# A change to a kernel

A Trainium2 kernel in Tile. Each change is traced through the code before it is run; then its result is given, and at the end why.

## The inputs

From the reference program:

~~~python
D_MODEL = 1024
BATCH = 1
SEQ = 256
DEPTH = 2
N_MIXERS = 2
N_HGRN_LAYERS = (DEPTH + 1) // 2
N_DSA_LAYERS = DEPTH // 2
HGRN_EXPAND = 128
HGRN_HEADS = D_MODEL // HGRN_EXPAND
HGRN_DK = HGRN_EXPAND
HGRN_DV = D_MODEL // HGRN_HEADS
HGRN_CHUNK = 32
ATT_HEADS = 16
ATT_HEAD_DIM = D_MODEL // ATT_HEADS
ATT_KV_HEADS = 2
ATT_GROUP = ATT_HEADS // ATT_KV_HEADS
IDX_HEADS = 8
IDX_HEAD_DIM = 64
TOPK_MAX = 256
Q_BLOCK = 128
DSA_SPLITS = (ATT_HEADS * ATT_HEAD_DIM, ATT_KV_HEADS * ATT_HEAD_DIM, ATT_KV_HEADS * ATT_HEAD_DIM,
              IDX_HEADS * IDX_HEAD_DIM, IDX_HEAD_DIM, IDX_HEADS)
DSA_IN_WIDTH = sum(DSA_SPLITS)
REL_BUCKETS = 32
REL_MAX_DIST = 128
D_FF = 2816
CONV_WIDTH = 3
EPS = 1e-6
NEG_BIG = -1e30
TINY = 1e-30
N_EVEN = (DEPTH + 1) // 2
N_ODD = DEPTH // 2
N_NORMS = 6
D_FF_2 = ((8 * D_MODEL // 3 + 127) // 128) * 128
FFN_RES = 0.5
SB_HEADS = 8
SB_HEAD_DIM = 64
SB_WIDTH = SB_HEADS * SB_HEAD_DIM
SB_BLOCK = 128
CONV_CH = D_MODEL // 2
def setup_inputs(seed=0):
    out = dict(first_inputs(seed))
    for name, value in second_inputs(seed + 1).items():
        if name != "x":
            out[name + "_2"] = value
    return out
def setup_inputs(seed=0):
    import zlib
    import numpy as np
    out = dict(_drawn_inputs(seed))
    spreads = {}
    factors = {'gla_b_gate_2': 8.0}
    for name, (base, spread) in spreads.items():
        noise = np.random.default_rng([zlib.crc32(name.encode()), seed]).standard_normal(out[name].shape)
        drawn = base * np.exp(spread * noise) if base else spread * noise
        out[name] = __import__('jax').numpy.asarray(drawn.astype(out[name].dtype))
    for name, factor in factors.items():
        out[name] = (out[name] * factor).astype(out[name].dtype)
    return out
~~~

## The kernel

This version passes the check below. Parts that the changes do not touch are left out, as marked.

~~~python
from contextlib import ExitStack
import numpy as np
import concourse.bass as bass
import concourse.tile as tile
from concourse import mybir
from concourse._compat import with_exitstack
F32 = mybir.dt.float32
F32R = mybir.dt.float32r
I32 = mybir.dt.int32
AF = mybir.ActivationFunctionType
OP = mybir.AluOpType
AX = mybir.AxisListType
PSUM = bass.MemoryType.PSUM
D = 1024
T = 256
# ... lines 16 to 26 left out
def _param_cols():
    off = 0
    for name, n in (
# ... lines 30 to 32 left out
        ("conv_dw_w_2", 124), ("conv_dw_b_2", 4), ("conv_ln_g_2", 4), ("conv_ln_b_2", 4),
# ... lines 34 to 39 left out
class Weights:
    def __init__(self, nc, ctx, tc, chunks, raw_bufs=3, bufs=4, ahead=3):
        self.nc = nc
        self.chunks = chunks
        self.raw_pool = ctx.enter_context(tc.tile_pool(name="wraw", bufs=raw_bufs))
        self.pool = ctx.enter_context(tc.tile_pool(name="wsplit", bufs=bufs))
        self.raw_bufs = raw_bufs
        self.ahead = ahead
        self.raw = {}
# ... lines 49 to 52 left out
        self.pool_cols = 0
# ... lines 54 to 58 left out
            t = self.raw_pool.tile([128, CW], F32, tag="raw", name=f"raw{c}")
# ... lines 60 to 62 left out
    def _queue(self):
# ... lines 64 to 67 left out
        while self.n_raw <= c:
            self._load()
        hi = self.pool.tile([128, CW], F32R, tag="whi", name=f"whi{c}")
        lo = self.pool.tile([128, CW], F32R, tag="wlo", name=f"wlo{c}")
        self.out[c] = (hi, lo)
        for i in range(2):
            self.pieces.append((c, i))
    def _low(self):
        if not self.open:
            return
        (c, i, pool_cols), self.open = self.open, None
        nc = self.nc
        hi, lo = self.out[c]
        raw = self.raw[c]
        n = self.chunks[c].shape[-1] // 2
        a = i * n
        if pool_cols and n > pool_cols:
            b = a + pool_cols
            nc.gpsimd.tensor_tensor(lo[:, a:b], raw[:, a:b], hi[:, a:b].bitcast(F32), OP.subtract)
            a = b
        b = (i + 1) * n
        nc.vector.tensor_tensor(lo[:, a:b], raw[:, a:b], hi[:, a:b].bitcast(F32), OP.subtract)
        if i == 1:
            self.raw.pop(c)
            self._load()
    def piece(self):
        if not self.pieces:
            return
        self._low()
        c, i = self.pieces.pop(0)
        n = self.chunks[c].shape[-1] // 2
        s = slice(i * n, (i + 1) * n)
        self.nc.scalar.activation(self.out[c][0][:, s], self.raw[c][:, s], AF.Copy)
        self.open = (c, i, self.pool_cols)
    def flush(self, low=False):
        while self.pieces:
            self.piece()
        if low:
            self._low()
    def catch_up(self):
        while self.pieces and self.pieces[0][0] <= self.pos + 1:
            self.piece()
        self._low()
    def start(self):
        for c in range(self.raw_bufs):
            t = self.raw[c] = self.raw_pool.tile([128, CW], F32, tag="raw", name=f"raw{c}")
            for s in (slice(0, CW // 2), slice(CW // 2, CW)) if c == 0 else (slice(0, CW),):
                self.nc.sync.dma_start(t[:, s], self.chunks[c][:, s])
                yield
        self.n_raw = self.raw_bufs
    def get(self):
        c = self.pos
        self.pos += 1
        while self.n_split <= c:
            self._queue()
        while self.pieces and self.pieces[0][0] <= c:
            self.piece()
        if self.open and self.open[0] <= c:
            self._low()
        self._queue()
        return self.out.pop(c)
@with_exitstack
def kernel_body(ctx: ExitStack, tc: tile.TileContext, a: dict, out: bass.AP, stop=None, dbg=None):
    nc = tc.nc
    ctx.enter_context(tc.manual_schedule())
    V, S, G, PE = nc.vector, nc.scalar, nc.gpsimd, nc.tensor
# ... lines 134 to 140 stand in the diff
        w = a[name]
        for i in idx:
            w = w[i]
        for c in range(w.shape[0]):
            chunks.append(w[c])
    add("hgrn_in"); add("hgrn_out")
    add("up", 0); add("down", 0)
    add("dsa_in"); add("dsa_v"); add("dsa_q"); add("dsa_out")
    add("up", 1); add("down", 1)
    for l in range(2):
        add("f1_in", l); add("f1_out", l)
        if l == 0:
            add("hyb_in"); add("hyb_out")
        else:
            add("gla_g"); add("gla_in"); add("gla_out")
        add("f2_in", l); add("f2_out", l)
    hT = st.tile([128, NK, T], F32, name="hT")
    xh = st.tile([128, NK, T], F32R, name="xh")
    xl = st.tile([128, NK, T], F32R, name="xl")
    par = cp.tile([128, NPAR], F32, name="par")
    W = Weights(nc, ctx, tc, chunks)
    start = W.start()
    nc.sync.dma_start(par[:, :8], a["par"][:, :8])
    next(start)
    for b in range(0, NK, 2):
        nc.sync.dma_start(hT[:, b:b + 2], a["x"][:, b:b + 2])
    next(start)
    next(start)
    nc.sync.dma_start(par[:, 8:], a["par"][:, 8:])
    ident = cp.tile([128, 128], F32, name="ident")
    nc.sync.dma_start(ident, a["ident"])
    for _ in start:
        pass
    W._queue()
    ones = cp.tile([128, 128], F32, name="ones")
    V.memset(ones, 1.0)
    def pcol(name, i=0, n=1):
        o = PARAMS[name][0] + i
        return par[:, o:o + n]
    g2 = cp.tile([128, 96], F32, name="g2")
    def post_gain(l, i):
        return g2[:, (l * 6 + i) * 8:(l * 6 + i + 1) * 8]
    class Stat:
        def __init__(self):
            self.n = 0
        def add(self, src, last=False, scale=1.0):
            if self.n == 0:
                self.acc = sm.tile([128, T], F32, tag="acc", name="acc", bufs=2)
                self.parts = [self.acc]
                S.activation(self.acc, src, AF.Square, scale=scale)
            else:
                sq = sm.tile([128, T], F32, tag="sq", name="sq", bufs=3)
                S.activation(sq, src, AF.Square, scale=scale)
                if last:
                    self.parts.append(sq)
                else:
                    G.tensor_tensor(self.acc, self.acc, sq, OP.add)
            self.n += 1
        def all(self, src, buf):
# ... lines 200 to 203 left out
            G.tensor_tensor(buf[:, 0:2], buf[:, 0:2], buf[:, 2:4], OP.add)
# ... lines 205 to 207 left out
        def sums(self):
            pss = [axp.tile([128, 512], F32, tag="ax", name="ps_st") for _ in range(2)]
# ... lines 210 to 230 left out
            for i in range(w):
                c = slice(i, i + 1)
                V.tensor_scalar(t["u"][:, c], t["t"][:, c], t["r"][:, c], 1.5, OP.mult, OP.add)
            for i in range(w):
                c = slice(i, i + 1)
                V.tensor_scalar(dg[:, i], ident, t["u"][:, c], t["z"][:, c], OP.mult, OP.mult)
            V.tensor_tensor(t["y"], t["u"], t["z"], OP.mult)
            return t["y"], dg
        V.tensor_tensor(t["u"], t["t"], t["r"], OP.mult)
        V.scalar_tensor_tensor(t["y"], t["u"], 1.5, t["z"], OP.add, OP.mult)
        return t["y"]
    def spread(dg):
        ps = axp.tile([128, 512], F32, tag="ax", name="ps_sp")
        for tt in range(2):
            PE.matmul(ps[:, tt * 128:(tt + 1) * 128], ones, dg[:, tt], start=True, stop=True)
        return ps[:, :T]
    def spread_copy(ps):
        rb = sm.tile([128, T], F32, tag="rb", name="rb", bufs=2)
        S.activation(rb, ps, AF.Copy)
        return rb
    class Scale:
        def __init__(self, stat, begun=None, by_block=False):
            self.stat, self.begun, self.by_block = stat, begun, by_block
        def find(self):
            self.stat.finish()
            self.y = self.stat.y
        def found(self):
            self.rb = spread_copy(spread(self.stat.dg))
    class FinalScale:
        def __init__(self, stat, stat2, norm):
            self.stat, self.stat2, self.norm = stat, stat2, norm
            self.begun, self.by_block = None, False
        def find(self):
            self.stat.finish()
            r = self.stat.y
            t = sm.tile([128, 2], F32, tag="rr", name="rr", bufs=1)
            for i, ps in enumerate(self.stat2.sums()):
                V.tensor_scalar(t[:, i:i + 1], ps, r[:, i:i + 1], r[:, i:i + 1], OP.mult, OP.mult)
            y = rstd([t], 2, D)
            self.y = sm.tile([128, 2], F32, tag="ry", name="ry", bufs=1)
            V.tensor_tensor(self.y, y, r, OP.mult)
            self.dg = sm.tile([128, 2, 128], F32, tag="dg2", name="dg2", bufs=2)
            for i in range(2):
                V.tensor_scalar(self.dg[:, i], ident, self.y[:, i:i + 1], None, OP.mult)
        def found(self):
            self.rb = spread_copy(spread(self.dg))
            rp = spread(self.stat.dg)
            for i in range(NK):
                V.scalar_tensor_tensor(hT[:, i], hT[:, i], self.norm[:, i:i + 1], rp, OP.mult, OP.mult)
    def split_x(kb, gain):
        S.activation(xh[:, kb], hT[:, kb], AF.Copy, scale=gain[:, kb:kb + 1])
        V.scalar_tensor_tensor(xl[:, kb], hT[:, kb], gain[:, kb:kb + 1], xh[:, kb].bitcast(F32), OP.mult, OP.subtract)
# ... lines 283 to 290 stand in the diff
        def work(b, ps):
# ... lines 292 to 301 stand in the diff
                    W.piece()
        c0 = 0
        if first or lead:
            slow = first and first.by_block
            c0 = min(nch, 2) if nk * 2 == tiles else 1
            nb = tiles * c0 // nk
            b0 = 0
            ws, pss = [], []
            if first and first.begun:
                w, t, joined = first.begun
                later.append([3, joined])
                ws, pss, b0 = [w], [t], 1
            while len(ws) < c0:
                ws.append(W.get())
            while 2 * len(pss) < nb:
                pss.append(mm_tile())
            early = first and not first.begun and not slow
            order = [(k, b, q) for q in ((0, 2), (1,)) for k in range(nk) for b in range(b0, nb)]
            if slow:
                order = [(k, b, (0, 2, 1)) for b in range(nb) for k in range(nk)]
            for k, b, q in order:
                if early and b == b0 and q == (1,) and k in (0, 6):
                    (first.found if k else first.find)()
                c, j = divmod(b * nk + k, tiles)
                for qq in q:
                    PE.matmul(pss[b // 2][:, b % 2], ws[c][qq == 2][:, j * 128:(j + 1) * 128], (ml if qq == 1 else mh)[:, k],
                              start=k == 0 and qq == 0 and (b % 2 == 0 or b == b0),
                              stop=k == nk - 1 and qq == 1 and (b % 2 == 1 or b == nb - 1))
            W.catch_up()
            if first:
                if not early:
                    later.extend(([1, first.find], [3, first.found]))
            for i, t in enumerate(pss):
                b = 2 * i + (not single)
                later.append([(1 if early else 3) + i, lambda b=b, t=t: work(b, t)])
        for c in range(c0, nch):
            hi, lo = W.get()
            if last:
                W.flush(low=True)
            for n, (j, q) in enumerate((j, q) for j in range(tiles) for q in (0, 1, 2)):
                b, k = divmod(c * tiles + j, nk)
                if k == 0 and q == 0 and (single or b % 2 == 0):
                    ps = mm_tile()
                PE.matmul(ps[:, 0 if single else b % 2], (lo if q == 2 else hi)[:, j * 128:(j + 1) * 128], (ml if q == 1 else mh)[:, k],
                          start=k == 0 and q == 0, stop=k == nk - 1 and q == 2)
                if n % 12 == 11:
                    tick()
                if k == nk - 1 and q == 2 and (single or b % 2 == 1):
# ... lines 350 to 357 stand in the diff
            hi, lo = W.get()
            kk, half = divmod(c, 2)
            if c == 2:
                drain(sides)
                evac, finish = after()
            if c == 2 or kk and gain is None:
                W.pool_cols = 512
                W.flush(low=True)
            for j in range(16):
                b, k = divmod(j, 4)
                b += half * 4
                o = pss[b // 2][:, b % 2]
                w = slice(j * 128, (j + 1) * 128)
                PE.matmul(o, hi[:, w], oh[kk][:, k], start=kk == 0 and k == 0 and b % 2 == 0, stop=False)
                PE.matmul(o, hi[:, w], ol[kk][:, k], start=False, stop=False)
                PE.matmul(o, lo[:, w], oh[kk][:, k], start=False, stop=kk == 1 and k == 3 and b % 2 == 1)
                if k == 3:
                    step(sides)
                    if not kk and gain is not None:
                        split_x(b, gain)
                    if kk and b % 2:
                        for _ in evac(b - 1, pss[b // 2]):
                            pass
            if c < 2:
                W.flush(low=c == 1)
        return finish()
    later = []
    def tick():
        for x in list(later):
            x[0] -= 1
            if x[0] <= 0:
                later.remove(x)
                x[1]()
    def run_a(nch, evac, sides=()):
        for c in range(nch):
            hi, lo = W.get()
            ps = mm_tile()
            for tt in range(2):
                o = ps[:, tt]
                for k in range(NK):
                    w = slice(k * 256, (k + 1) * 256)
                    x = slice(tt * 128, (tt + 1) * 128)
                    PE.matmul(o, xh[:, k, x], hi[:, w], start=k == 0, stop=False)
                    PE.matmul(o, xh[:, k, x], lo[:, w], start=False, stop=False)
                    PE.matmul(o, xl[:, k, x], hi[:, w], start=False, stop=k == NK - 1)
                    if k % 4 == 3:
                        tick()
                if tt == 1:
                    for _ in evac(c, ps):
                        W.piece()
                step(sides)
            W.flush()
    def step(sides):
        for s in list(sides):
            if next(s, "end") == "end":
                sides.remove(s)
    def drain(sides):
        while sides:
            step(sides)
    def staggered(gens):
        live = []
        gens = list(gens)
        while gens or live:
            if gens:
                live.append(gens.pop(0))
            for g in list(live):
                if next(g, "end") == "end":
                    live.remove(g)
            yield
    def alternate(gens):
        gens = list(gens)
        while gens:
            g = gens.pop(0)
            if next(g, "end") != "end":
                gens.append(g)
# ... lines 433 to 437 left out
    def after_plain(gain, pool):
        stat = Stat()
        def evac(b, ps):
# ... lines 441 to 444 left out
            for i, _ in bs:
                split_x(i, gain)
            for i, _ in bs:
# ... lines 448 to 450 left out
    def new_x(gain, buf, update, update_g, begun):
# ... lines 452 to 457 left out
                V.scalar_tensor_tensor(xl[:, i], hT[:, i], gain[:, i:i + 1], xh[:, i].bitcast(F32), OP.mult, OP.subtract)
        def lo_g(b):
            hg = sm.tile([128, 2, T], F32, tag="hg2", name="hg", bufs=1)
            for i in (b, b + 1):
                S.activation(hg[:, i - b], hT[:, i], AF.Copy, scale=gain[:, i:i + 1])
            G.tensor_tensor(xl[:, b:b + 2], hg, xh[:, b:b + 2].bitcast(F32), OP.subtract)
        update_g(6)
        update(0)
        hi(0)
        update(2)
        hi(2)
        lo_g(2)
        update(4)
        hi(4)
        lo(0)
        hi(6)
        lo(4)
        lo(6)
        stat.all(hT, buf)
        return Scale(stat, begun)
    def after_norm(post, gain, pool, split=True):
        stat = Stat()
        fg = pool.tile([128, NK, T], F32, name="fg")
        if gain is not None:
            bh = pool.tile([128, NK, T], F32R, name="bh")
            bl = pool.tile([128, NK, T], F32R, name="bl")
            pg = sm.tile([128, NK], F32, tag="pg", name="pg", bufs=2)
            V.tensor_tensor(pg, post, gain, OP.mult)
        rest = []
        def parts(bs):
            if gain is not None:
                for i, p in bs:
                    V.scalar_tensor_tensor(bl[:, i], p, pg[:, i:i + 1], bh[:, i].bitcast(F32), OP.mult, OP.subtract)
            for i, p in bs:
                V.tensor_scalar(fg[:, i], p, post[:, i:i + 1], None, OP.mult)
        def evac(b, ps):
            if b == 0:
                warm_sqrt()
            bs = blocks(b, ps)
            for i, p in bs:
                stat.add(p, last=i == NK - 1)
            if gain is not None:
                for i, p in bs:
                    S.activation(bh[:, i], p, AF.Copy, scale=pg[:, i:i + 1])
            if bs[-1][0] < NK - 1:
                parts(bs)
            else:
                rest.append(lambda: parts(bs))
            yield
            if gain is not None and split:
                for i in ((0, 1), (2,), (3,), (4,), (5,), (6,), (7,), ())[b]:
                    split_x(i, gain)
        def finish():
            if gain is not None:
                w = W.get()
                psa = mm_tile()
                psb = axp.tile([128, 512], F32, tag="ax", name="ps_b")[:, :T]
                for o, mh, ml in ((psa[:, 0], xh, xl), (psb, bh, bl)):
                    for k in range(NK):
                        c = slice(k * 128, (k + 1) * 128)
                        PE.matmul(o, w[0][:, c], mh[:, k], start=k == 0, stop=False)
                        PE.matmul(o, w[1][:, c], mh[:, k], start=False, stop=False)
                        PE.matmul(o, w[0][:, c], ml[:, k], start=False, stop=k == NK - 1)
                        if o is not psb and k == 2:
                            stat.finish()
                            rest[0]()
                        if o is psb and k == 0:
                            rp = spread(stat.dg)
            else:
                rest[0]()
                stat.finish()
                rp = spread(stat.dg)
            V.tensor_tensor(fg[:, 0], fg[:, 0], rp, OP.mult)
            rb = spread_copy(rp)
            def update(b, e=V, r=rp, n=2):
                for c in range(b, b + 2, n):
                    s = slice(c, c + n)
                    if c or b:
                        e.tensor_tensor(fg[:, s], fg[:, s], bc(r, n), OP.mult)
                    e.tensor_tensor(hT[:, s], hT[:, s], fg[:, s], OP.add)
                    if gain is None:
                        nc.sync.dma_start(out[:, s], hT[:, s])
            if gain is None:
                update(6, G, rb)
                update(0, n=1)
                update(2)
                update(4)
                return
            def joined():
                t = sm.tile([128, T], F32, tag="hg", name="hg", bufs=1)
                V.tensor_tensor(t, psb, rb, OP.mult)
                V.tensor_tensor(psa[:, 0], psa[:, 0], t, OP.add)
            return new_x(gain, fg, lambda b: update(b, n=1 if b == 0 else 2), lambda b: update(b, G, rb), (w, psa, joined))
        return evac, finish
    def after_final(norm, gain, pool):
        stat, stat2 = Stat(), Stat()
        ng = sm.tile([128, NK], F32, tag="pg", name="pg", bufs=2)
        V.tensor_tensor(ng, norm, gain, OP.mult)
        def evac(b, ps):
            if b == 0:
                warm_sqrt()
            V.tensor_tensor(hT[:, b], ps, hT[:, b], OP.add)
            split_x(b, ng)
            stat.add(hT[:, b], last=b == NK - 1)
            stat2.add(hT[:, b], last=b == NK - 1, scale=norm[:, b:b + 1])
            yield
        return evac, lambda: FinalScale(stat, stat2, norm)
    def ffn(r, after, conv=None):
        with tc.tile_pool(name="ffn", bufs=1, reuse_waits="tile") as fp, ExitStack() as up:
            ft = up.enter_context(tc.tile_pool(name="fft", bufs=2, reuse_waits="tile"))
            hh = fp.tile([128, NF, T], F32R, name="hh")
            hl = fp.tile([128, NF, T], F32R, name="hl")
            if conv is not None:
                us = [ft.tile([128, 2, T + 2], F32, name=f"u{i}", bufs=1) for i in range(3)]
                for u in us:
                    G.memset(u[:, :, 0:2], 0.0)
            def evac_conv(b, ps):
                j = b // 2
                u = us[j % 3]
                def w(i, k):
                    return pcol("ffn_conv_w", (conv * 3 + k) * 2 * NF + i * NF + j)
                V.tensor_tensor(u[:, :, 2:], ps, bc(r.rb, 2), OP.mult)
                for i in range(2):
                    S.activation(ps[:, i], u[:, i, 2:], AF.Identity, bias=pcol("ffn_conv_b", conv * 2 * NF + i * NF + j), scale=w(i, 2))
# ... lines 582 to 590 left out
                G.tensor_tensor(s, s, y[:, 1], OP.mult)
                split2(hh[:, j], hl[:, j], s, G)
            def evac_glu(b, ps):
# ... lines 594 to 599 left out
                G.tensor_tensor(s, s, u[:, 1], OP.mult)
                yield
                split2(hh[:, j], hl[:, j], s, G)
            W.pool_cols = 0
            run_b(22, NK, xh, xl, evac_glu if conv is None else evac_conv, first=r, lag=conv is not None)
            up.close()
            W.pool_cols = 0
# ... lines 607 to 609 left out
    def decay_levels(Ft, QE, KE, nh, lmask, AT, ready):
        while not ready():
# ... lines 612 to 623 left out
        for li, m in enumerate(LEVELS):
# ... lines 625 to 636 left out
            G.tensor_tensor(k4[:, :, 0], k4[:, :, 0], fo.to_broadcast([128, nh * nb, m]), OP.mult)
            V.tensor_tensor(q4[:, :, 1], q4[:, :, 1], fe.to_broadcast([128, nh * nb, m]), OP.mult)
            if m < 64:
                G.tensor_tensor(fo, fo, fe, OP.mult)
# ... lines 641 to 651 left out
    def decay_out(pool, heads, dv, I, gain, Gt, oh, ol, gated):
# ... lines 653 to 658 left out
        for i, (h, at) in enumerate(heads):
# ... lines 660 to 680 left out
        while not gated():
# ... lines 682 to 700 left out
    def hgrn(r, after):
        W.pool_cols = POOL['hgrn']
        with ExitStack() as ctx2:
            p = ctx2.enter_context(tc.tile_pool(name="hg", bufs=1, reuse_waits="tile"))
# ... lines 705 to 709 left out
            s = pcol("hgrn_lower_bounds", 0, 8)
# ... lines 711 to 716 left out
            I = p.tile([128, 2, D], F32, name="I")
# ... lines 718 to 720 left out
            lv = [ctx2.enter_context(ExitStack()) for _ in range(2)]
            for i in (1, 0):
                lp = lv[i].enter_context(tc.tile_pool(name=f"hgl{i}", bufs=1, reuse_waits="tile"))
# ... lines 724 to 736 left out
            def evac_q(b, ps):
                V.tensor_tensor(Q[b // 4][:, b % 4:b % 4 + 2], ps, bc(r.rb, 2), OP.mult)
                done.append(b)
                yield
            def evac_g(b, ps):
# ... lines 742 to 745 left out
                done.append(b + 10)
            done = []
            oh, ol = [None] * 2, [None] * 2
            def half(i):
                yield from decay_levels(Ft[i], Q[i], K[i], 4, lmask, AT[i], lambda: 4 * i + 2 in done)
                if i == 0:
                    lv[0].close()
                    pool.append(ctx2.enter_context(tc.tile_pool(name="hgo", bufs=1, reuse_waits="tile")))
                while not pool or 8 not in done:
# ... lines 755 to 759 left out
                for u in (0, 2):
                    hs = [(4 * i + h, AT[i][:, h]) for h in (u, u + 1)]
                    us.append(decay_out(po, hs, 128, I, pcol("hgrn_gate_norm"), Gt, oh[i][:, u:u + 2], ol[i][:, u:u + 2],
                                        lambda b=4 * i + u: b + 10 in done))
                yield from staggered(us)
                done.append(20 + i)
# ... lines 766 to 772 left out
            done.append(8)
            run_b(4, NK, xh, xl, evac_g, sides=sides)
            while 20 not in done:
                step(sides)
            return run_o(oh, ol, lambda: after(pool[0]), sides)
    def dsa(r, after):
        W.pool_cols = POOL['dsa']
        with tc.tile_pool(name="ds", bufs=1, reuse_waits="tile") as p, \
                tc.tile_pool(name="dsd", bufs=1, space=bass.MemoryType.DRAM) as dp:
# ... lines 782 to 792 left out
            cq = ch.enter_context(tc.tile_pool(name="dsc", bufs=1, reuse_waits="tile"))
# ... lines 794 to 817 left out
            def evac_q(b, ps):
                V.tensor_tensor(qT[:, b:b + 2], ps, bc(r.rb, 2), OP.mult)
                ready.append(b // 2)
                yield
            def choose():
                sc = p.tile([128, 384], F32, name="sc")
                for tt, h0, nh in ((0, 0, 8), (1, 0, 4), (1, 4, 4)):
                    n = (tt + 1) * 128
                    dst = sc[:, tt * 128:tt * 128 + n]
                    pss = [axp.tile([128, 512], F32, tag="ax", name="ps_ix") for _ in range(2)]
# ... lines 828 to 852 left out
                for u in range(8):
                    for lo, n in ((0, 128), (128, 256)):
                        d = bm[:, 2 * u:2 * u + 2, lo:lo + n]
                        G.tensor_tensor(d, d, bc(sc[:, lo:lo + n][:, ::-1], 2), OP.add)
                yield
            def heads(p):
                st = {}
                def logits(u):
                    pss = [axp.tile([128, 512], F32, tag="ax", name="ps_lg") for _ in range(2)]
# ... lines 862 to 899 left out
                def values(u):
# ... lines 901 to 909 left out
                    done.append(u)
                for n in range(11):
                    while n < 8 and n // 2 not in ready:
                        yield
                    for f, d in ((logits, 0), (turn, 2), (exps, 1), (turned, 2), (biased, 0), (values, 3)):
                        if 0 <= n - d < 8:
                            f(n - d)
                    yield
            def core():
                yield from choose()
                ch.close()
                with tc.tile_pool(name="dsh", bufs=1, reuse_waits="tile") as hp:
                    yield from heads(hp)
            ready = []
            done = []
            run_b(1, NK, xh, xl, evac_kw, first=r)
            run_b(2, NK, xh, xl, evac_scaled(qi, r))
            ps = axp.tile([128, 512], F32, tag="ax", name="ps_rb")
            PE.matmul(ps[0:32, :], rel, onehot, start=True, stop=True)
            bv = cq.tile([128, 512], F32, tag="rl", name="bv", bufs=2)[0:32]
            S.activation(bv, ps[0:32, :], AF.Copy)
            bd = dp.tile([32, 512], F32, name="bd")
            nc.scalar.dma_start(bd, bv)
            for lo, n in ((0, 128), (128, 256)):
                src = bass.AP(tensor=bd.tensor, offset=bd.offset, ap=[[1, 128], [512, 16], [1, n]])
                nc.scalar.dma_start(bm[:, :, lo:lo + n], src)
            sides = [core()]
            run_b(1, NK, xh, xl, evac_v, single=True, tiles=8, sides=sides)
            run_b(4, NK, xh, xl, evac_q, sides=sides)
            while 3 not in done:
                step(sides)
            return run_o(oh, ol, lambda: after(p), sides)
    def hyb(r, after, gain):
        W.pool_cols = POOL['hyb']
        with ExitStack() as ctx2:
            po = ctx2.enter_context(tc.tile_pool(name="hyo", bufs=1, reuse_waits="tile"))
            oh = [po.tile([128, 4, T], F32R, name=f"oh{i}") for i in range(2)]
            ol = [po.tile([128, 4, T], F32R, name=f"ol{i}") for i in range(2)]
            parts = ctx2.enter_context(ExitStack())
            p = parts.enter_context(tc.tile_pool(name="hy", bufs=1, reuse_waits="tile"))
            tri = p.tile([128, 128], F32, name="tri")
            nc.scalar.dma_start(tri, a["tri"])
            sbm = p.tile([128, 384], F32, name="sbm")
            nc.scalar.dma_start(sbm, a["sb_mask"])
            PAD = 30
            c = p.tile([128, 4, T + PAD], F32, name="c")
            G.memset(c[:, :, 0:PAD], 0.0)
            qT = p.tile([128, 4, T], F32, name="qT")
            kT = p.tile([128, 4, T], F32, name="kT")
            vt = p.tile([128, 2, 512], F32, name="vt")
            cv = p.tile([128, 4, T], F32, name="cv")
            cg = p.tile([128, 4, T], F32, name="cg")
            def evac_u(b, ps):
                t = p.tile([128, 2, T], F32, tag="ut", name="ut", bufs=2)
                V.tensor_tensor(t, ps, bc(r.rb, 2), OP.mult)
                yield
# ... lines 966 to 980 stand in the diff
                    if k == 0:
                        S.activation(cg[:, j], x, AF.Copy, scale=w)
                    else:
                        t = p.tile([128, T], F32, tag="tp", name="tp", bufs=4)
                        S.activation(t, x, AF.Copy, scale=w)
                        G.tensor_tensor(cg[:, j], cg[:, j], t, OP.add)
                for jj in (0, 2):
                    while jj + 1 not in conv_ready:
# ... lines 989 to 994 stand in the diff
                            tap_v(*dv.pop(0))
                        for _ in range(-(-len(gv) // n)):
# ... lines 997 to 1004 stand in the diff
                V.tensor_tensor(s, s, cv[:, 3], OP.add)
                while 3 not in done:
                    yield
                ps = axp.tile([128, 512], F32, tag="ax", name="ps_mu")
                PE.matmul(ps[:, :T], ones, s, start=True, stop=True)
                stat = Stat()
                for j in range(4):
                    V.scalar_tensor_tensor(cv[:, j], ps[:, :T], -1.0 / 512, cv[:, j], OP.mult, OP.add)
                    stat.add(cv[:, j], last=j == 3)
                yield
                stat.finish(512)
                yield
                rc = spread_copy(spread(stat.dg))
                V.tensor_tensor(cv, cv, bc(rc, 4), OP.mult)
                for j in range(4):
                    S.activation(cv[:, j], cv[:, j], AF.Silu, bias=pcol("conv_ln_b_2", j), scale=pcol("conv_ln_g_2", j))
                split2(oh[1], ol[1], cv)
                yield
            def heads():
                z, e, q, o = {}, {}, {}, {}
                def scores(h):
                    c = slice(h % 2 * 64, h % 2 * 64 + 64)
                    q[h] = ps = axp.tile([128, 512], F32, tag="ax", name="ps_z")
                    PE.matmul(ps[:, 0:256], kT[c, h // 2, 0:128], qT[c, h // 2], start=True, stop=True)
                    PE.matmul(ps[:, 256:384], kT[c, h // 2, 128:256], qT[c, h // 2, 128:256], start=True, stop=True)
                def masked(h):
                    z[h] = p.tile([128, 384], F32, tag="z", name="z", bufs=5)
                    e[h] = p.tile([128, 384], F32, tag="e", name="e", bufs=3)
                    V.scalar_tensor_tensor(z[h], q.pop(h)[:, :384], 0.125, sbm, OP.mult, OP.add)
                def log1p(h):
                    S.activation(e[h], z[h], AF.Abs)
                    S.activation(e[h], e[h], AF.Exp, scale=-1.0)
                    S.activation(e[h], e[h], AF.Ln, bias=1.0)
                def softplus(h):
                    V.scalar_tensor_tensor(e[h], z[h], 0.0, e[h], OP.max, OP.add)
                def suffix(h):
                    L = e.pop(h)
                    q[h] = ps = axp.tile([128, 512], F32, tag="ax", name="ps_sf")
                    PE.matmul(ps[:, 0:256], tri, L[:, 0:256], start=True, stop=False)
                    PE.matmul(ps[:, 128:256], ones, L[:, 256:384], start=False, stop=True)
                    PE.matmul(ps[:, 256:384], tri, L[:, 256:384], start=True, stop=True)
                def rest(h):
                    V.tensor_tensor(z[h], z[h], q.pop(h)[:, :384], OP.subtract)
                def exp(h):
                    S.activation(z[h], z[h], AF.Exp)
                def values(h):
                    if h % 2 == 0:
                        o[0] = axp.tile([128, 512], F32, tag="ax", name="ps_sv")
                    w = z.pop(h)
                    ps = o[0][h % 2 * 64:h % 2 * 64 + 64, 0:256]
                    d = slice(h * 64, (h + 1) * 64)
                    PE.matmul(ps, vt[:, 0, d], w[:, 0:256], start=True, stop=False)
                    PE.matmul(ps[:, 128:256], vt[:, 1, d], w[:, 256:384], start=False, stop=True)
                def split(h):
                    if h % 2:
                        split2(oh[0][:, h // 2], ol[0][:, h // 2], o[0][:, :T])
                        done.append(h // 2)
                for n in range(12):
                    while n < 8 and n // 2 not in ready:
                        yield
                    if n == 0:
                        S.preload_act_table_set("natural_log_exp_and_others")
                    for f, d in ((values, 4), (suffix, 2), (scores, 0), (log1p, 1), (exp, 3),
                                 (rest, 2), (masked, 0), (softplus, 1), (split, 4)):
                        if 0 <= n - d < 8:
                            f(n - d)
                    yield
            def evac_kq(b, ps):
                dst, c = (kT, qT)[b // 2 % 2], b // 4 * 2
                V.tensor_tensor(dst[:, c:c + 2], ps, bc(r.rb, 2), OP.mult)
                if dst is qT:
                    ready.extend((c, c + 1))
                yield
            ready, done, conv_ready = [], [], []
            sides = [dw()]
            run_b(4, NK, xh, xl, evac_u, first=r, sides=sides)
            run_a(2, evac_tok(vt, r), sides)
            sides.insert(0, heads())
            W.pool_cols = 256
            run_b(4, NK, xh, xl, evac_kq, sides=sides)
            while 3 not in done:
                step(sides)
            def behind():
                parts.close()
                return after(ctx2.enter_context(tc.tile_pool(name="hyf", bufs=1, reuse_waits="tile")), split=False)
            return run_o(oh, ol, behind, sides, gain)
    def gla(r, after, gain):
        W.pool_cols = POOL['gla']
        with ExitStack() as ctx2:
            po = ctx2.enter_context(tc.tile_pool(name="glp", bufs=1, reuse_waits="tile"))
            oh = [po.tile([128, 4, T], F32R, name=f"oh{i}") for i in range(2)]
            ol = [po.tile([128, 4, T], F32R, name=f"ol{i}") for i in range(2)]
            parts = ctx2.enter_context(ExitStack())
            p = parts.enter_context(tc.tile_pool(name="gl", bufs=1, reuse_waits="tile"))
            lmask = p.tile([128, 7 * 128], I32, name="lmask")
            nc.scalar.dma_start(lmask, a["lmask"])
            I = p.tile([128, 2, D], F32, name="I")
            Gt = p.tile([128, 8, T], F32, name="Gt")
            AT = [p.tile([128, 2, 384], F32, name=f"AT{i}") for i in range(2)]
            Ft = [p.tile([128, 2, T], F32, name=f"Ft{i}") for i in range(2)]
            Q = [p.tile([128, 2, T], F32, name=f"Q{i}") for i in range(2)]
            K = [p.tile([128, 2, T], F32, name=f"K{i}") for i in range(2)]
            gp = parts.enter_context(ExitStack())
            lp = gp.enter_context(tc.tile_pool(name="gll", bufs=1, reuse_waits="tile"))
            wg = lp.tile([32, 512], F32, name="wg")
            nc.scalar.dma_start(wg, a["gla_wg"])
            glr = lp.tile([128, T], F32, name="glr")
            def evac_g(b, ps):
                V.tensor_tensor(glr, ps, r.rb, OP.mult)
                done.append(40)
                yield
            def gates():
                while 40 not in done:
                    yield
                pss = [axp.tile([128, 512], F32, tag="ax", name="ps_g") for _ in range(2)]
                for j in range(4):
                    PE.matmul(pss[j // 2][:, j % 2 * T:(j % 2 + 1) * T], wg[:, j * 128:(j + 1) * 128], glr[0:32], start=True, stop=True)
                S.preload_act_table_set("natural_log_exp_and_others")
                z = [lp.tile([128, 2 * T], F32, name=f"gz{i}") for i in range(2)]
                e = [lp.tile([128, 2 * T], F32, name=f"ge{i}") for i in range(2)]
                for j in range(4):
                    c = slice(j % 2 * T, (j % 2 + 1) * T)
                    S.activation(z[j // 2][:, c], pss[j // 2][:, c], AF.Identity, bias=pcol("gla_b_gate_2", j))
                yield
                for i in range(2):
                    V.scalar_tensor_tensor(e[i], z[i], -1.0, z[i], OP.mult, OP.min)
                for i in range(2):
                    S.activation(e[i], e[i], AF.Exp)
                    S.activation(e[i], e[i], AF.Ln, bias=1.0)
                yield
                for i in range(2):
                    V.scalar_tensor_tensor(z[i], z[i], 0.0, e[i], OP.min, OP.subtract)
                    S.activation(Ft[i].rearrange("p a b -> p (a b)"), z[i], AF.Exp, scale=1.0 / 16)
                yield
                done.append(41)
                gp.close()
                pool.append(parts.enter_context(tc.tile_pool(name="glo", bufs=1, reuse_waits="tile")))
            def evac_qk(b, ps):
# ... lines 1143 to 1145 left out
                else:
                    V.scalar_tensor_tensor(Q[i], ps, float(128 ** -0.5), bc(r.rb, 2), OP.mult, OP.mult)
                    done.append(i)
                yield
            def evac_r(b, ps):
# ... lines 1151 to 1154 left out
                done.append(b + 10)
            done = []
            pool = []
            def half(i):
                yield from decay_levels(Ft[i], Q[i], K[i], 2, lmask, AT[i], lambda: i in done and 41 in done)
                while 8 not in done:
                    yield
                us = []
                for u in range(2):
                    h = 2 * i + u
                    us.append(decay_out(pool[0], [(h, AT[i][:, u])], 256, I, pcol("gla_norm_g_2", 0, 2), Gt,
                                        oh[i][:, 2 * u:2 * u + 2], ol[i][:, 2 * u:2 * u + 2], lambda h=h: 2 * h + 10 in done))
                yield from staggered(us)
                done.append(20 + i)
            run_b(1, NK, xh, xl, evac_g, single=True, tiles=8, first=r)
# ... lines 1170 to 1172 left out
            done.append(8)
            run_b(4, NK, xh, xl, evac_r, sides=sides)
            while 20 not in done:
                step(sides)
            def behind():
                parts.close()
                return after(ctx2.enter_context(tc.tile_pool(name="glf", bufs=1, reuse_waits="tile")), split=False)
            return run_o(oh, ol, behind, sides, gain)
    gain = pcol("attn_norm", 0, 8)
    W.piece()
    W._low()
    for b in range(NK):
        split_x(b, gain)
    W.flush(low=True)
    W._queue()
    W.flush(low=True)
# ... lines 1189 to 1191 left out
    W._queue()
    W.flush(low=True)
    V.tensor_copy(g2, pcol("norm_g_2", 0, 96))
# ... lines 1195 to 1198 left out
    ng = [[pcol("norm_g_2", (l * 6 + i) * 8, 8) for i in range(6)] for l in range(2)]
# ... lines 1200 to 1205 left out
    phases = [
        lambda r: hgrn(r, plain(pcol("ffn_norm", 0, 8))),
        lambda r: ffn(r, plain(pcol("attn_norm", 8, 8)), conv=0),
        lambda r: dsa(r, plain(pcol("ffn_norm", 8, 8))),
        lambda r: ffn(r, final(pcol("final_norm", 0, 8), ng[0][0]), conv=1),
# ... lines 1211 to 1313 left out
~~~

## The check

Each version is built for the chip and then run in the instruction-level simulator with its race detector on. The run must end, and the outputs must be finite and agree with the reference within bounds. A version can fail by a data race, a semaphore race, a deadlock, NaN or inf, wrong values, a read of memory that it has not written, or a refusal by the build. The simulator fills memory that was never written with NaN and refuses most reads of bytes that still belong to an earlier tile. Tile gives a tile its slot at its first write; tiles of one tag take their slots in the order in which the code first writes them, while other ready work may be reordered; a deadlock over slots is found when the kernel is built.

## Change 1, to the kernel above

~~~diff
--- before.py
+++ after.py
@@ -134,7 +134,7 @@
     cp = ctx.enter_context(tc.tile_pool(name="const", bufs=1))
     st = ctx.enter_context(tc.tile_pool(name="state", bufs=1))
     sm = ctx.enter_context(tc.tile_pool(name="small", bufs=3))
-    mmp = ctx.enter_context(tc.tile_pool(name="mm", bufs=4, space=PSUM))
+    mmp = [ctx.enter_context(tc.tile_pool(name=f"mm{i}", bufs=2, space=PSUM)) for i in range(2)]
     axp = ctx.enter_context(tc.tile_pool(name="ax", bufs=4, space=PSUM))
     chunks = []
     def add(name, *idx):
@@ -283,8 +283,11 @@
     def split2(hi, lo, src, eng=None):
         S.activation(hi, src, AF.Copy)
         (eng or V).tensor_tensor(lo, src, hi.bitcast(F32), OP.subtract)
+    lent = [0, 1]
     def mm_tile():
-        return mmp.tile([128, 2, T], F32, tag="mm", name="mm")
+        i = lent.pop(0)
+        lent.append(i)
+        return mmp[i].tile([128, 2, T], F32, tag="mm", name="mm")
     def run_b(nch, nk, mh, ml, evac, sides=(), single=False, first=None, tiles=16, last=False, lead=False, lag=False):
         ps = None
         behind = []
@@ -292,10 +295,10 @@
             g = evac(b, ps[:, 0]) if single else evac(b - 1, ps)
             if lag:
                 next(g)
-                W.piece()
-                step(behind)
-                W.piece()
-                step(behind)
+                for _ in range(2):
+                    if b < nch * tiles // nk - 1:
+                        W.piece()
+                    step(behind)
                 behind.append(g)
             else:
                 for _ in g:
@@ -350,8 +353,11 @@
                     work(b, ps)
                 if n % 24 == 23:
                     step(sides)
+            if not lag or c < nch - 1:
+                W.flush()
+        if lag:
+            drain(behind)
             W.flush()
-        drain(behind)
     def run_o(oh, ol, after, sides=(), gain=None):
         pss = [mm_tile() for _ in range(4)]
         for c in range(4):
@@ -966,15 +972,16 @@
                 S.activation(t[:, 1], t[:, 1], AF.Sigmoid)
                 G.tensor_tensor(c[:, b // 2, PAD:], t[:, 0], t[:, 1], OP.mult)
                 conv_ready.append(b // 2)
-            NP, SN = (13, 13, 13, 13), (11, 11, 11, 11)
+            NP, SN = (11, 11, 11, 11), (11, 11, 11, 11)
             def dw():
+                pv = []
                 def tap_v(j, k):
                     w = pcol("conv_dw_w_2", k * 4 + j)
                     x = c[:, j, k:k + T]
                     if k == NP[j]:
-                        V.tensor_scalar(cv[:, j], x, w, pcol("conv_dw_b_2", j), OP.mult, OP.add)
+                        V.tensor_scalar(pv[j // 2][:, j % 2], x, w, pcol("conv_dw_b_2", j), OP.mult, OP.add)
                     else:
-                        V.scalar_tensor_tensor(cv[:, j], x, w, cv[:, j], OP.mult, OP.add)
+                        V.scalar_tensor_tensor(pv[j // 2][:, j % 2], x, w, pv[j // 2][:, j % 2], OP.mult, OP.add)
                 def tap_g(j, k):
                     w = pcol("conv_dw_w_2", k * 4 + j)
                     x = c[:, j, k:k + T]
@@ -989,6 +996,9 @@
                         yield
                     dv = [(j, k) for k in range(NP[jj], 31) for j in (jj, jj + 1)]
                     gv = [(j, k) for k in range(NP[jj]) for j in (jj, jj + 1)]
+                    if not pv:
+                        lent.remove(1)
+                    pv.append(mmp[1].tile([128, 2, T], F32, tag="mm", name="cv"))
                     n = SN[jj]
                     while dv or gv:
                         for _ in range(-(-len(dv) // n)):
@@ -997,8 +1007,8 @@
                             tap_g(*gv.pop(0))
                         n -= 1
                         yield
-                for j in range(4):
-                    G.tensor_tensor(cv[:, j], cv[:, j], cg[:, j], OP.add)
+                    V.tensor_tensor(cv[:, jj:jj + 2], pv[jj // 2], cg[:, jj:jj + 2], OP.add)
+                lent.append(1)
                 s = p.tile([128, T], F32, name="cs")
                 V.tensor_tensor(s, cv[:, 0], cv[:, 1], OP.add)
                 V.tensor_tensor(s, s, cv[:, 2], OP.add)
~~~

### Trace

1. The diff, hunk by hunk.
 - Line 134: PSUM pool `mm` (4 bufs) becomes `mm0` and `mm1`, 2 bufs each.
 - Line 283: `mm_tile` rotates over the list `lent`.
 - Line 292: a lagged evacuation skips `W.piece()` on its last block.
 - Line 350: `W.flush()` in the chunk loop becomes conditional on `lag`; `drain(behind)` now runs only for `lag`.
 - Line 966: `NP` goes from 13 to 11. Vector taps write `pv[j // 2][:, j % 2]`, not `cv[:, j]`.
 - Line 989: on the first pair `lent.remove(1)`, and one `mmp[1]` tile per pair is appended to `pv`.
 - Line 997: the join becomes `V.tensor_tensor(cv[:, jj:jj + 2], pv[jj // 2], cg[:, jj:jj + 2], OP.add)` for each pair, then `lent.append(1)`.

2. PSUM space. A tile [128, 2, 256] of F32 is 2048 bytes per partition, one bank. 2 + 2 + 4 (`ax`) = 8 banks, which is all of them. It fits.

3. Does the alternation equal the old rotation of four? With `lent` of two, tiles go 0,1,0,1, and each pool has 2 slots, so tile n follows tile n-4, as before. `run_o` takes four tiles, two per pool. `psa` in `finish` follows `pss[0]`, whose readers are issued before it. This closes while `lent` holds both numbers.

4. Lag hunks. In the last block the two `step(behind)` calls remain and only `W.piece()` is skipped. Afterwards come `drain(behind)` and `W.flush()`, so the remaining pieces are split. `behind` gets entries only under `lag`, so the conditional drain loses nothing. Closed.

5. Operands of the taps. `V.scalar_tensor_tensor(pv.., x, w, pv.., ...)` has one tensor input in PSUM, and `x` and `w` are in SBUF; the output is fp32. The Trainium skill's PSUM page allows at most one PSUM tensor input per VectorE instruction and 4-byte writes. The join reads `pv` from PSUM and `cg` from SBUF, on Vector. Legal. The first tap k = 11 = `NP[j]` writes with the bias, and later k accumulate. `tap_g` covers k = 0..10 and k = 0 starts `cg`. All 31 taps are covered, and each half of `pv` is written before it is read.

6. First slot of `pv`. At `lent.remove(1)` the current `ps` may be an open tile of `mm1`. Then the tile before it in `mm1` is a lead tile whose evacuation was already issued, because `conv_ready` contains 1 only after that. `pv[0]` takes that slot. `pv[1]` is written 11 trips later, when that `ps` has been evacuated. No cycle here. With `lent = [0]`, `run_b` and `run_a` evacuate each tile when it ends, so two slots suffice.

7. Question: is 1 back in `lent` before `run_o` runs `pss = [mm_tile() for _ in range(4)]`? That needs a count of resumptions of `dw`.
 Trips per pair: `dv` has 20 × 2 = 40 entries, n = 11: 4,4,4,4,4,4,4,3,3,3,3, which totals 40 in 11 trips. `gv` has 22, two per trip. One `yield` per trip. Resumption 12 does the first join and the first trip of the second pair; resumption 22 does the last trip and yields; resumption 23 does the second join and `lent.append(1)`.

8. When is resumption 1? `run_b(4, NK, xh, xl, evac_u, first=r, sides=sides)`: `c0` = 2, `nb` = 4, and the chunk loop runs c = 2, 3. Steps come at n = 23 and 47, ticks at n = 11, 23, 35, 47.
 `r` comes from the f1 feed-forward before. The phase line is left out, but the six norms per layer (`ng`) with `post_gain` point to `after_norm`, whose `finish` returns `new_x(..., (w, psa, joined))`, that is `Scale(stat, begun)` with `begun` set.
 So `early` is false and the lead blocks are queued with counts 3 and 4: `work(1)` at n = 35, `work(3)` at n = 47 of c = 2. `evac_u` then appends 1 to `conv_ready` at n = 47, in the tick that precedes the step. Resumption 1 falls there; at n = 23 `dw` only yields.

9. The count onward. c = 3 gives resumptions 2 and 3. `run_a(2, ...)` steps once per `tt`, four in all: 4 to 7. `run_b(4, ..., evac_kq)` steps eight times: 8 to 15.
 `heads` in that run: `ready` gets 0 and 1 from pair b = 2, at c = 1, n = 47, so trip n = 0 of `heads` is the step there. Trips 1, 2, 3 follow at the next three steps. `ready` gets 2 and 3 at c = 3, n = 47, before that step, which is trip 4.
 Then `while 3 not in done: step(sides)`: `split(7)` comes at trip n = 11 (d = 4), so trips 5 to 11, seven steps. They give `dw` resumptions 16 to 22. After the seventh, 3 is in `done` and the loop ends.
 `dw` has just yielded after its last trip. The second join and `lent.append(1)` have not run, so `lent` is [0].

10. Consequence in `run_o`. All four `pss` come from `mmp[0]`, which has two slots. c = 0 (`half` 0) writes `pss[0]` and `pss[1]`. The first `step(sides)` in c = 0 performs `lent.append(1)`, but the four tile objects are already taken. c = 1 (`half` 1) first writes `pss[2]`, which needs a slot of `mm0`. `pss[0]` and `pss[1]` cannot be released: c = 2 accumulates into them with `kk` = 1, and `evac(b - 1, pss[b // 2])` comes only under `kk and b % 2`. Those matmuls stand behind the waiting one on the same PE queue. The wait can never be met: a cycle over slots.

11. The opposite case. With `early` true the counts would be 1 and 2, resumption 1 would be at n = 23, and the seventh step would be resumption 23, just in time. So the result hinges on `begun`. Besides the norms, the chunk order supports it: `finish` takes `w = W.get()`, the first `hyb_in` chunk after `f1_out`, and `hyb` itself ends through `after(..., split=False)`, an argument only `after_norm` has among the printed ones.

12. Weighing. The splits, spaces, operands and first reads close. The one fault is the return of pool 1 a single step late, certain on every schedule since the trace order is fixed in Python. The forecast is a slot deadlock in the hybrid mixer's output projection, found at build. The remaining doubt is the unprinted phase line.

Verdict before the run: it deadlocks (chance of passing: 14 in 100).

### Result

The version deadlocked.

~~~text
DeadlockException: Deadlock detected!
Tile mm_11027 (needed by I-11155, InstMatmult from kernel.py::377) is waiting for a slot of tag 'mm' (without tag= or offset=, a tile's tag is its name) of pool 'mm0' (bufs=2); all of that tag's slots are held by mm_11025, mm_11026.
Tile whi146_11223 (needed by I-11234, InstActivation from kernel.py::100) is waiting for a slot of tag 'whi' of pool 'wsplit' (bufs=4); all of that tag's slots are held by whi142_10651, whi143_10754, whi144_11029, whi145_11153.
Tile raw149_11240 (needed by I-11241, InstDMACopy from kernel.py::60) is waiting for a slot of tag 'raw' of pool 'wraw' (bufs=3); all of that tag's slots are held by raw146_11147, raw147_11213, raw148_11221.
If the tiles on a line above must be live at the same time, raise bufs= for their tag or give some of them another tag.
  line 1319, in kernel: with _tile.TileContext(nc) as tc:
~~~

## Trying a fix

Steps 7 to 10 found this. `mm_11025` and `mm_11026` are `pss[0]` and `pss[1]`; `mm_11027` is `pss[2]`, all from `mm0` (bufs=2), and I-11155 is its first matmul. The `whi` and `raw` lines are later weight chunks queued behind that wait.

~~~diff
--- before.py
+++ after.py
@@ -1093,5 +1093,5 @@
             W.pool_cols = 256
             run_b(4, NK, xh, xl, evac_kq, sides=sides)
-            while 3 not in done:
+            while 3 not in done or 1 not in lent:
                 step(sides)
             def behind():
~~~

One further step runs the second join and `lent.append(1)`, so `run_o` takes two tiles from each pool. Both `pv` tiles have been read by then. With 3 in `done`, that step also issues the mean matmul and the squares before `run_o`; `heads` has ended, so the `ax` slots can come free. The remaining steps of `dw` fit in the first chunk. The PSUM total stays at 8 banks. The remaining risk is a later fault hidden by the deadlock. Chance of passing: 87 in 100.

The patched version passed the check.

The patched version passes, so the deadlock is cured with the borrowed pool and the Vector taps kept; a chip run was not made. The mean matmul now goes ahead of the projection's first matmuls on the PE queue. Skipping the yield after the last trip in `dw` is another, untested place. The reading of the `whi` and `raw` lines of the message rests in part on left-out lines of `Weights`.

## Why change 1 failed

The rule comes from the message and the code: a tile waits for good when every slot of its tag is held by a tile whose last use can run only after the waiting write. Before the change, `mm` was one pool of 4 bufs and the taps accumulated in `cv`, in SBUF. `run_o` could take its four tiles however far `dw` had got.

On a chip. The build stops while the instructions are being ordered, so no program exists and nothing reaches a chip.

The trace in hindsight. The forecast was right. Steps 7 to 10 decided it: 11 trips per pair, the append at resumption 23, the side loop ending at 22.

Recounted: 20 × 2 = 40 vector taps in 11 trips, 22 taps in `gv`; 1 + 2 + 4 + 8 + 7 = 22 resumptions.

Steps 8 and 11 rested on the left-out phase line for `begun`. The failing run settles that 1 was not yet in `lent`; the exact resumption is not printed. Step 3's match of `psa` with `pss[0]` holds in the patched version, where `lent` is [0, 1] before `run_o`. The trace named no second fault, and the pass of the patched version shows none.

To carry over. When a generator borrows slots of a pool and hands them back after some of its resumptions, check that the return comes before the next request that needs those slots. A count of resumptions shows whether it does; an exit test that includes the return, as in the patch, is one way to make it certain.
